# A change to a kernel

A Trainium2 kernel in Tile for eight cores. Each change is traced through the code before it is run; then its result is given, and at the end why.

## The inputs

From the reference program:

~~~python
D_MODEL = 1024
BATCH = 1
SEQ = 2048
DEPTH = 1
CHUNK = 64
QBLOCK = 128
HEAD_DIM = 64
MIX_WIDTH = D_MODEL
A_HEADS = 4
A_WIDTH = A_HEADS * 2 * HEAD_DIM
B_HEADS = 8
B_WIDTH = B_HEADS * HEAD_DIM
IN_WIDTH = 6 * 512
D_FF = ((8 * D_MODEL // 3 + 255) // 256) * 256
PLE_DIM = 256
ROPE_THETA = 10000.0
LN_EPS = 1e-5
DEEPNORM_ALPHA = (2.0 * DEPTH) ** 0.25
DEEPNORM_BETA = (8.0 * DEPTH) ** -0.25
kernel_name = "hymba_diff_stickbreak_deepnorm_encoder"
_first_inputs = setup_float32
_narrow_inputs = setup_float32
~~~

The reference program's inputs, by name, type and shape, before any split over the cores:

~~~text
x: bfloat16 [1, 2048, 1024]
p: bfloat16 [1, 1, 2048, 256]
ln_emb_g: bfloat16 [1024]
ln_emb_b: bfloat16 [1024]
w_in: bfloat16 [1, 1024, 3072]
lam_q1: bfloat16 [1, 64]
lam_k1: bfloat16 [1, 64]
lam_q2: bfloat16 [1, 64]
lam_k2: bfloat16 [1, 64]
subln_g: bfloat16 [1, 128]
w_out: bfloat16 [1, 1024, 1024]
ln1_g: bfloat16 [1, 1024]
ln1_b: bfloat16 [1, 1024]
w_ffn_gate: bfloat16 [1, 1024, 2816]
w_ffn_up: bfloat16 [1, 1024, 2816]
w_ffn_down: bfloat16 [1, 2816, 1024]
ln2_g: bfloat16 [1, 1024]
ln2_b: bfloat16 [1, 1024]
w_ple_gate: bfloat16 [1, 1024, 1024]
b_ple_gate: bfloat16 [1, 1024]
w_ple_proj: bfloat16 [1, 256, 1024]
ln3_g: bfloat16 [1, 1024]
ln3_b: bfloat16 [1, 1024]
~~~

## The kernel

This version passes the check below.

~~~python
import numpy as np
import ml_dtypes
from concourse import mybir
import concourse.bass as bass
BF = mybir.dt.bfloat16
F16 = mybir.dt.float16
F32 = mybir.dt.float32
ACT = mybir.ActivationFunctionType
ALU = mybir.AluOpType
AX = mybir.AxisListType
ENG = mybir.EngineType
ALPHA = 2.0 ** 0.25
EPS = 1e-5
GROUPS = [list(range(8))]
NEG = -1e30
def input_shard_spec():
    return {}
def _consts():
    P = 128
    ident = np.eye(P)
    rot = np.zeros((P, P))
    for d in range(32):
        rot[64 + d + 32, 64 + d] = -1.0
        rot[64 + d, 64 + d + 32] = 1.0
    kk, qq = np.meshgrid(np.arange(P), np.arange(P), indexing="ij")
    strict = np.where(kk >= qq, NEG, 0.0)
    mq = np.zeros((P, P))
    mq[64, 0:64] = NEG
    mk = np.zeros((P, P))
    mk[64, 64:128] = 1.0
    cb = np.concatenate([ident, rot, strict, mq, mk], axis=1).astype(ml_dtypes.bfloat16)
    ntri = np.where(kk >= qq, -1.0, 0.0)
    sel = np.zeros((16, 16))
    for b in range(16):
        sel[b, 0:b] = 1.0
    ch = np.concatenate([ntri, np.broadcast_to(sel.reshape(1, -1), (P, 256))], axis=1).astype(np.float16)
    ksel = np.zeros((64, 2048))
    for b in range(16):
        ksel[b, b * 128:(b + 1) * 128] = -1.0
        ksel[32 + b, b * 128:(b + 1) * 128] = -1.0
    inv = (1.0 / (np.float32(10000.0) ** (np.arange(0, 64, 2, dtype=np.float32) / np.float32(64)))).astype(np.float32)
    ang = np.arange(2048, dtype=np.float32)[:, None] * inv[None, :]
    ang = np.concatenate([ang, ang], axis=-1).T
    cs = np.stack([np.cos(ang), np.sin(ang)], axis=1)
    return cb, ch, ksel.astype(ml_dtypes.bfloat16), cs.astype(ml_dtypes.bfloat16)
def _merge(*gens):
    state = [[g, n, 0] for g, n in gens]
    while state:
        s = min(state, key=lambda s: (s[2] + 0.5) / s[1])
        try:
            next(s[0])
            s[2] += 1
        except StopIteration:
            state.remove(s)
def _run(gen):
    for _ in gen:
        pass
def kernel(tc, ins, outs):
    nc = tc.nc
    with tc.manual_schedule(engines={ENG.PE, ENG.Activation, ENG.DVE, ENG.Pool, ENG.SP}):
        _body(tc, nc, ins, outs[0])
def _body(tc, nc, ins, out):
    cb_np, ch_np, ks_np, cs_np = _consts()
    cb_d = nc.inline_tensor(cb_np, name="cst_b")
    ch_d = nc.inline_tensor(ch_np, name="cst_h")
    ks_d = nc.inline_tensor(ks_np, name="cst_ks")
    cs_d = nc.inline_tensor(cs_np, name="cst_cs")
    with (
        tc.sbuf_pool(name="cp", bufs=1) as cp,
        tc.sbuf_pool(name="sm", bufs=2) as sm,
        tc.sbuf_pool(name="wa", bufs=1, side="right") as wa,
        tc.psum_pool(name="pp", bufs=6) as pp,
        tc.psum_pool(name="pa", bufs=1) as pa,
    ):
        wb_cm = tc.sbuf_pool(name="wb", bufs=1, side="right")
        wb = wb_cm.__enter__()
        wk_cm = tc.sbuf_pool(name="wk", bufs=3, side="right")
        wk = wk_cm.__enter__()
        hp_cm = tc.sbuf_pool(name="hp", bufs=1, side="right")
        hp = hp_cm.__enter__()
        rp_cm = tc.sbuf_pool(name="rp", bufs=2, side="right")
        rp = rp_cm.__enter__()
        hq_cm = tc.sbuf_pool(name="hq", bufs=1)
        hq = hq_cm.__enter__()
        def bank():
            return pp.tile([128, 512], F32, name="s", tag="s")
        def bankb():
            return pp.tile([128, 8, 128], BF, name="sb", tag="s")
        def acc(j):
            return pa.tile([128, 512], F32, name=f"acc{j}")
        def load(t, src):
            nc.sync.dma_start(out=t, in_=src)
        def flat(name):
            return ins[name][0, :] if len(ins[name].shape) == 2 else ins[name][:]
        def bcast(t, name):
            load(t, flat(name).rearrange("(o n) -> o n", o=1).partition_broadcast(128))
            return t
        cb = cp.tile([128, 5, 128], BF, name="cb")
        nc.scalar.dma_start(out=cb[:].rearrange("p a b -> p (a b)"), in_=cb_d[:, :])
        ident, rotm, smask, mqm, mkm = (cb[:, i] for i in range(5))
        PN = (("ln_emb_g", 8), ("ln_emb_b", 8), ("ln1_g", 8), ("ln1_b", 8), ("ln2_g", 8), ("ln2_b", 8), ("subln_g", 1))
        pcb = cp.tile([128, 49], BF, name="pcb")
        pcf = cp.tile([128, 49], F32, name="pcf")
        cols = {}
        o = 0
        for n, w in PN:
            cols[n] = pcf[:, o:o + w]
            if o < 16:
                nc.scalar.dma_start(out=pcb[:, o:o + w], in_=flat(n).rearrange("(k p) -> p k", p=128))
            o += w
        pid = nc.sync.partition_id()
        xs = [hq.tile([128, 1024], BF, name=f"x{t}") for t in range(2)]
        for t in range(2):
            load(xs[t][:], ins["x"][0, bass.ds(pid * 128 + t * 1024, 128), :])
        wi = hp.tile([128, 8, 448], BF, name="wi")
        wv = ins["w_in"][0].rearrange("(k p) n -> p k n", p=128)
        for o, s, w in ((0, pid * 64 + 1536, 64), (64, pid * 64, 64), (128, pid * 64 + 2048, 64), (192, pid * 64 + 512, 64)):
            load(wi[:, :, o:o + w], wv[:, :, bass.ds(s, w)])
        K4 = wa.tile([128, 4, 2048], BF, name="K4")
        KA, KB, QA, QB = (K4[:, i] for i in range(4))
        cs = hq.tile([128, 2, 2048], BF, name="cs")
        ch = wb.tile([128, 384], F16, name="ch")
        ntri = ch[:, 0:128]
        mhalf = cp.tile([128, 4], F32, name="mhalf")
        nc.gpsimd.memset(mhalf[:], -0.5)
        warm = sm.tile([128, 1], F32, name="warm", bufs=1)
        nc.scalar.activation(warm[:], mhalf[:, 0:1], ACT.Softplus)
        dum = hq.tile([128, 512], BF, name="dum")
        nc.vector.memset(dum[:], 0.0)
        def spin(n):
            ps = bank()
            for _ in range(n):
                nc.tensor.matmul(ps[:], lhsT=dum[:, 0:128], rhs=dum[:], start=True, stop=True)
        def ln_stat(y, js, st):
            for j in js:
                nc.vector.bn_stats(out=st[:, j, :], in_=y[:, j * 512:(j + 1) * 512])
        def ln_rs(st):
            mv = sm.tile([128, 2], F32, name="mv")
            nc.vector.bn_aggr(out=mv[:], in_=st[:].rearrange("p a b -> p (a b)"))
            rs = sm.tile([128, 1], F32, name="rs")
            nc.gpsimd.tensor_scalar(out=rs[:], in0=mv[:, 1:2], scalar1=EPS, scalar2=None, op0=ALU.add)
            nc.gpsimd.tensor_tensor(out=rs[:], in0=rs[:], in1=mhalf[:, 0:1], op=ALU.pow)
            return mv, rs
        def ln_apply(y, mv, rs, pool, name):
            xh = pool.tile([128, 1024], BF, name=name)
            for j in range(2):
                sl = slice(j * 512, (j + 1) * 512)
                nc.vector.tensor_scalar(out=xh[:, sl], in0=y[:, sl], scalar1=mv[:, 0:1], scalar2=rs[:], op0=ALU.subtract, op1=ALU.mult)
            return xh
        def new_st():
            return sm.tile([128, 2, 6], F32, name="st")
        def transposed(xh, dsts, g, b):
            for h in range(2):
                ps = bankb()
                for k in range(4):
                    kt = h * 4 + k
                    nc.tensor.transpose(ps[:, k], xh[:, kt * 128:(kt + 1) * 128], ident)
                for k in range(4):
                    kt = h * 4 + k
                    if h == 0:
                        nc.vector.tensor_scalar(out=dsts[h][:, k, :], in0=ps[:, k], scalar1=g[:, kt:kt + 1], scalar2=b[:, kt:kt + 1], op0=ALU.mult, op1=ALU.add)
                    else:
                        nc.scalar.activation(dsts[h][:, k, :], ps[:, k], ACT.Identity, bias=b[:, kt:kt + 1], scale=g[:, kt:kt + 1])
        xhs, has, hos = [], [], []
        for t in range(2):
            hos.append([hq.tile([128, 4, 128], BF, name=f"ho{t}{h}") for h in range(2)])
            has.append([hp.tile([128, 8, 4, 128], BF, name=f"ha{t}{h}") for h in range(2)])
        def view(a):
            return a[:].rearrange("p r k f -> p r (k f)")
        spin(8)
        def after_send(ap):
            nc.gpsimd.memset(ap, 0.0)
        with tc.collective(replica_groups=GROUPS, shared_outs=[view(a) for h in has for a in h], sems=4) as cc:
            for t in range(2):
                st = new_st()
                ln_stat(xs[t], (0, 1), st)
                mv, rs = ln_rs(st)
                xhs.append(ln_apply(xs[t], mv, rs, hq, f"xh{t}"))
                if t == 0:
                    nc.vector.tensor_copy(pcf[:, 0:16], pcb[:, 0:16])
                transposed(xhs[t], hos[t], cols["ln_emb_g"], cols["ln_emb_b"])
                for h in range(2):
                    inc = cc.remote_dma_broadcast_einops(view(has[t][h]), hos[t][h][:].rearrange("p k f -> p (k f)"),
                                                         remote_sem=cc.sems[2 * t + h], repeat="R p f -> S p R f")
                spin(8)
                if t == 0:
                    after_send(cs[64:128, 0, 0:1])
                    after_send(wi[:, 0, 256:257])
            for i in range(4):
                cc.wait_inc(cc.sems[i], inc, acquire=[view(has[i // 2][i % 2])])
        for j in range(2):
            load(cs[64:128, j, 0:1024], cs_d[:, j, 0:1024])
        for o, s, w in ((256, pid * 64 + 2560, 64), (320, (pid // 2) * 128 + 1024, 128)):
            load(wi[:, :, o:o + w], wv[:, :, bass.ds(s, w)])
        after_send(cs[64:128, 0, 1024:1025])
        for j in range(2):
            load(cs[64:128, j, 1024:2048], cs_d[:, j, 1024:2048])
        after_send(KB[64:128, 0:1])
        load(KB[64:128, :], ks_d[:, :])
        load(ch[:], ch_d[:, :])
        o = 0
        for n, w in PN:
            if o >= 16:
                load(pcb[:, o:o + w], flat(n).rearrange("(k p) -> p k", p=128))
            o += w
        bcs = hq.tile([128, 2, 1024], BF, name="bcs")
        bcast(bcs[:, 0], "ln_emb_g")
        bcast(bcs[:, 1], "ln_emb_b")
        bc1 = cp.tile([128, 2, 1024], BF, name="bc1")
        bcast(bc1[:, 0], "ln1_g")
        bcast(bc1[:, 1], "ln1_b")
        lams = sm.tile([128, 4, 64], BF, name="lams", bufs=1)
        for i, n in enumerate(("lam_q1", "lam_k1", "lam_q2", "lam_k2")):
            load(lams[:, i], ins[n][0:1, :].partition_broadcast(128))
        nc.gpsimd.memset(KA[0:64, :], 0.0)
        nc.gpsimd.memset(KA[0:1, :], 1.0)
        c2 = wb.tile([128, 16, 128], BF, name="c2")
        nc.gpsimd.memset(c2[:], 0.0)
        V = wb.tile([128, 16, 193], BF, name="V")
        nc.gpsimd.memset(V[:, :, 192:193], 1.0)
        def resid(r, xh, g, b):
            nc.gpsimd.tensor_tensor(out=r[:], in0=xh[:], in1=g, op=ALU.mult)
            nc.gpsimd.tensor_tensor(out=r[:], in0=r[:], in1=b, op=ALU.add)
            return r
        hres = [cp.tile([128, 1024], BF, name=f"hres{t}") for t in range(2)]
        def qk_mm(ps, c, qk, kts):
            r0 = (c % 2) * 4
            for kt in kts:
                nc.tensor.matmul(ps[:], lhsT=wi[:, kt, qk * 128:qk * 128 + 128], rhs=has[c // 2][kt // 4][:, r0:r0 + 4, kt % 4, :],
                                 start=(kt == 0), stop=(kt == 7))
        def qk_out(ps, c, qk):
            sl = slice(c * 512, (c + 1) * 512)
            tmp = rp.tile([128, 512], BF, name="qkraw", bufs=4)
            nc.scalar.activation(tmp[:], ps[:], ACT.Copy, scale=0.125 if qk == 0 else 1.0)
            nc.gpsimd.tensor_copy((QB, KB)[qk][0:64, sl], tmp[0:64, :])
            t1 = rp.tile([128, 512], BF, name="ropet1")
            nc.vector.tensor_tensor(out=t1[64:128, :], in0=tmp[64:128, :], in1=cs[64:128, 0, sl], op=ALU.mult)
            return tmp, t1
        def qk_rope(tmp, t1, c, qk):
            sl = slice(c * 512, (c + 1) * 512)
            rp_ = bank()
            nc.tensor.matmul(rp_[:], lhsT=rotm, rhs=tmp[:], start=True, stop=True)
            t2 = rp.tile([128, 512], BF, name="ropet2")
            nc.vector.tensor_tensor(out=t2[64:128, :], in0=rp_[64:128, :], in1=cs[64:128, 1, sl], op=ALU.mult)
            nc.vector.tensor_tensor(out=(QA, KA)[qk][64:128, sl], in0=t1[64:128, :], in1=t2[64:128, :], op=ALU.add)
        def qk_second():
            late = []
            for c in (2, 3):
                for qk in range(2):
                    ps = acc(qk)
                    qk_mm(ps, c, qk, range(0, 4))
                    yield
                    qk_mm(ps, c, qk, range(4, 8))
                    late.append((*qk_out(ps, c, qk), c, qk))
                    if len(late) > 1:
                        qk_rope(*late.pop(0))
                    yield
            yield
            while late:
                qk_rope(*late.pop(0))
        def v_block(blk):
            t, r = blk // 8, blk % 8
            ps = acc(blk % 2)
            for kt in range(8):
                nc.tensor.matmul(ps[:, 0:192], lhsT=has[t][kt // 4][:, r, kt % 4, :], rhs=wi[:, kt, 256:448], start=(kt == 0), stop=(kt == 7))
            nc.scalar.activation(V[:, blk, 0:192], ps[:, 0:192], ACT.Copy)
        sps = [(wa if c == 3 else wb).tile([128, 4 * c + 4, 512], F16, name=f"sp{c}") for c in range(4)]
        mp = wb.tile([128, 16, 4], F32, name="mp")
        def pass1(c):
            nb = 4 * c + 4
            mx = [(4 * c + qi, pc) for qi in range(4) for pc in range(c + 1)]
            sp = sps[c]
            for b0 in range(0, nb, 2):
                post = []
                for b in (b0, b0 + 1):
                    i = b - 4 * c
                    off = max(0, i) * 128
                    z = bank()
                    nc.tensor.matmul(z[:, off:512], lhsT=KB[0:64, b * 128:(b + 1) * 128], rhs=QB[0:64, c * 512 + off:(c + 1) * 512], start=True, stop=True)
                    qb, pc = mx[b]
                    n = min(512, (qb + 1) * 128 - pc * 512)
                    s = bank()
                    diag = pc == qb // 4
                    nc.tensor.matmul(s[:, 0:n], lhsT=QA[64:128, qb * 128:(qb + 1) * 128], rhs=KA[64:128, pc * 512:pc * 512 + n], start=True, stop=not diag)
                    if diag:
                        nc.tensor.matmul(s[:, n - 128:n], lhsT=mqm[64:128, :], rhs=mkm[64:128, :], start=False, stop=True)
                    post.append((b, i, off, z, qb, pc, n, s))
                for b, i, off, z, qb, pc, n, s in post:
                    nc.scalar.activation(sp[:, b, off:512], z[:, off:512], ACT.Softplus)
                    if i >= 0:
                        nc.gpsimd.affine_select(out=sp[:, b, off:off + 128], in_=sp[:, b, off:off + 128], pattern=[[1, 128]],
                                                compare_op=ALU.is_gt, fill=0.0, base=0, channel_multiplier=-1)
                    nc.vector.tensor_reduce(out=mp[:, qb, pc:pc + 1], in_=s[:, 0:n], axis=AX.X, op=ALU.max)
                yield
        def carry(c):
            sp = sps[c]
            cps = bank()
            for qi in range(4):
                qb = 4 * c + qi
                b0 = min(1, qb)
                for b in range(b0, qb + 1):
                    nc.tensor.matmul(cps[:, qi * 16:qi * 16 + 16], lhsT=sp[:, b, qi * 128:(qi + 1) * 128],
                                     rhs=ch[:, 128 + b * 16:144 + b * 16], start=(b == b0), stop=(b == qb))
                if qi % 2:
                    yield
            m = sm.tile([128, 4], F32, name="mrow")
            cc_ = slice(4 * c, 4 * c + 4)
            nc.vector.tensor_reduce(out=m[:], in_=mp[:, cc_, 0:c + 1], axis=AX.X, op=ALU.max)
            nc.vector.tensor_scalar(out=c2[:, cc_, 0:1].rearrange("p a o -> p (a o)"), in0=m[:], scalar1=-1.0, scalar2=None, op0=ALU.mult)
            cv = cps[:, 0:64].rearrange("p (a m) -> p a m", m=16)
            nc.vector.tensor_copy(c2[:, cc_, 64:80], cv)
            nc.vector.tensor_tensor(out=c2[:, cc_, 96:112], in0=cv, in1=c2[:, cc_, 64:80], op=ALU.subtract)
            yield
            mt = bankb()
            for qi in range(4):
                nc.tensor.transpose(mt[:, qi], c2[:, 4 * c + qi], ident)
            sl = slice(c * 512, (c + 1) * 512)
            mtf = mt[:, 0:4].rearrange("p a b -> p (a b)")
            nc.vector.tensor_copy(QA[0:64, sl], mtf[0:64, :])
            nc.vector.tensor_copy(QB[64:128, sl], mtf[64:128, :])
            yield
        send = [wb.tile([128, 8, 192], BF, name=f"send{t}") for t in range(2)]
        recvb = [cp.tile([128, 8, 192], BF, name=f"recv{t}") for t in range(2)]
        pend = []
        accs = {}
        def pv():
            c, b, pT, aT = pend.pop(0)
            if b == 0:
                accs[c] = [acc(j) for j in range(2)]
            i = b - 4 * c
            for qi in range(max(0, i), 4):
                a = accs[c][qi // 2]
                o = (qi % 2) * 256
                last = b == 4 * c + qi
                nc.tensor.matmul(a[:, o + 64:o + 193], lhsT=pT[:, qi * 128:(qi + 1) * 128], rhs=V[:, b, 64:193],
                                 start=(b == 0 and qi % 2 == 0), stop=last, skip_group_check=True)
                nc.tensor.matmul(a[:, o:o + 64], lhsT=aT[:, qi * 128:(qi + 1) * 128], rhs=V[:, b, 0:64],
                                 start=False, stop=last, skip_group_check=True)
            for j in range(2):
                if b == 4 * c + 2 * j + 1:
                    t, d = c // 2, (4 * c + 2 * j) % 8
                    a = accs[c][j][:].rearrange("p (q f) -> p q f", q=2)
                    rl = sm.tile([128, 2, 1], F32, name="rl")
                    nc.vector.reciprocal(rl[:], a[:, :, 192:193])
                    nc.vector.tensor_tensor(out=send[t][:, d:d + 2, 64:192], in0=a[:, :, 64:192], in1=rl[:].broadcast_to([128, 2, 128]), op=ALU.mult)
                    nc.vector.tensor_copy(send[t][:, d:d + 2, 0:64], a[:, :, 0:64])
        def pass2(c):
            nb = 4 * c + 4
            sp = sps[c]
            for b in range(nb):
                i = b - 4 * c
                off = max(0, i) * 128
                qs = slice(c * 512 + off, (c + 1) * 512)
                ks = slice(b * 128, (b + 1) * 128)
                S = bank()
                nc.tensor.matmul(S[:, off:512], lhsT=KA[:, ks], rhs=QA[:, qs], start=True, stop=True)
                Es = bank()
                nc.tensor.matmul(Es[:, off:512], lhsT=KB[:, ks], rhs=QB[:, qs], start=True, stop=False)
                nc.tensor.matmul(Es[:, off:512], lhsT=ntri, rhs=sp[:, b, off:512], start=False, stop=(i < 0))
                if i >= 0:
                    nc.tensor.matmul(Es[:, off:off + 128], lhsT=ident, rhs=smask, start=False, stop=True)
                pT = wk.tile([128, 512], BF, name="pT")
                aT = wk.tile([128, 512], BF, name="aT")
                nc.scalar.activation(pT[:, off:512], S[:, off:512], ACT.Exp)
                if i >= 0:
                    nc.vector.memset(pT[64:128, off:off + 64], 0.0)
                nc.scalar.activation(aT[:, off:512], Es[:, off:512], ACT.Exp)
                pend.append((c, b, pT, aT))
                if len(pend) > 1:
                    pv()
                yield
        def exchange(t):
            with tc.collective(replica_groups=GROUPS, shared_outs=[recvb[t][:]], sems=1) as cc:
                (recv,) = cc.sems
                inc = cc.remote_dma_broadcast_einops(recvb[t][:], send[t][:], remote_sem=recv, rearrange="R p S f -> S p R f")
                cc.wait_inc(recv, inc, acquire=[recvb[t][:]])
        pss = [acc(0), acc(1), bank(), bank()]
        for kts in (range(0, 4), range(4, 8)):
            for n in range(4):
                qk_mm(pss[n], n // 2, n % 2, kts)
                if kts[0]:
                    pss[n] = (*qk_out(pss[n], n // 2, n % 2), n // 2, n % 2)
                    if n:
                        qk_rope(*pss[n - 1])
        v_block(0)
        qk_rope(*pss[3])
        for blk in (1, 2, 3):
            v_block(blk)
        gu = {}
        def load_gu(g, view_):
            n = min(512, 2816 - g * 512)
            for j, w in enumerate(("w_ffn_gate", "w_ffn_up")):
                load(view_[:, j, :, 0:n], ins[w][0, :, g * 512:g * 512 + n].rearrange("(k p) n -> p k n", p=128))
            gu[g] = view_
        pools = {}
        def open_pool(name, **kw):
            pools[name] = tc.sbuf_pool(name=name, bufs=1, **kw)
            return pools[name].__enter__()
        def close_pool(name):
            pools.pop(name).__exit__(None, None, None)
        wga = []
        def p1():
            late = []
            for c in range(4):
                for k, _ in enumerate(pass1(c)):
                    yield
                    if k >= 1 and late:
                        try:
                            next(late[0])
                        except StopIteration:
                            late.pop(0)
                if c < 3:
                    late.append(carry(c))
                if c in (1, 2):
                    resid(hres[c - 1], xhs[c - 1], bcs[:, 0], bcs[:, 1])
                if c == 2:
                    hq_cm.__exit__(None, None, None)
                    wga.append(open_pool("wga"))
                    for g in range(3):
                        load_gu(g, wga[0].tile([128, 2, 8, 512], BF, name=f"gu{g}"))
            for g in late:
                _run(g)
        first = p1()
        def some(n):
            for _ in range(n):
                next(first)
                yield
        _merge((qk_second(), 9), (some(6), 6))
        def vs():
            for blk in range(4, 13):
                v_block(blk)
                yield
        _merge((vs(), 9), (first, 14))
        nc.scalar.activation(warm[:], mhalf[:, 0:1], ACT.Exp)
        g3 = carry(3)
        next(g3)
        next(g3)
        v_block(13)
        next(g3)
        lexp = cp.tile([128, 2], F32, name="lexp")
        for i in range(2):
            pr = sm.tile([128, 64], F32, name="lpr")
            nc.vector.tensor_tensor(out=pr[:], in0=lams[:, 2 * i], in1=lams[:, 2 * i + 1], op=ALU.mult)
            nc.vector.tensor_reduce(out=lexp[:, i:i + 1], in_=pr[:], axis=AX.X, op=ALU.add)
        v_block(14)
        _run(g3)
        v_block(15)
        nlam = cp.tile([128, 1], F32, name="nlam")
        nc.scalar.activation(lexp[:], lexp[:], ACT.Exp)
        nc.vector.tensor_scalar(out=nlam[:], in0=lexp[:, 1:2], scalar1=lexp[:, 0:1], scalar2=-0.2, op0=ALU.subtract, op1=ALU.add)
        nc.vector.tensor_copy(pcf[:, 16:49], pcb[:, 16:49])
        sg = cp.tile([128, 1], F32, name="sg")
        nc.vector.tensor_scalar(out=sg[:], in0=cols["subln_g"], scalar1=0.8, scalar2=None, op0=ALU.mult)
        rp_cm.__exit__(None, None, None)
        hp_cm.__exit__(None, None, None)
        wgt = open_pool("wgb")
        tp = open_pool("tp")
        wo = wgt.tile([128, 8, 1024], BF, name="wo")
        for k in range(0, 8, 4):
            load(wo[:, k:k + 4], ins["w_out"][0, k * 128:(k + 4) * 128, :].rearrange("(k p) n -> p k n", p=128))
        load_gu(3, wgt.tile([128, 2, 8, 512], BF, name="gu3"))
        def resid_add(pss_, r):
            y = tp.tile([128, 1024], F32, name="y", bufs=2)
            st = new_st()
            for j in range(2):
                sl = slice(j * 512, (j + 1) * 512)
                nc.vector.scalar_tensor_tensor(out=y[:, sl], in0=r[:, sl], scalar=ALPHA, in1=pss_[j][:], op0=ALU.mult, op1=ALU.add)
                ln_stat(y, (j,), st)
            return (y, *ln_rs(st))
        def combine(t):
            rv = recvb[t][:].rearrange("p (h m) f -> p h m f", m=2)
            d = tp.tile([128, 4, 128], F32, name="d")
            nc.vector.scalar_tensor_tensor(out=d[:], in0=rv[:, :, 1, 64:192], scalar=nlam[:], in1=rv[:, :, 0, 64:192], op0=ALU.mult, op1=ALU.add)
            ma = tp.tile([128, 8, 128], BF, name="ma")
            sq = tp.tile([128, 4, 128], F32, name="sq", tag="y", bufs=2)
            nc.vector.tensor_tensor(out=sq[:], in0=d[:], in1=d[:], op=ALU.mult)
            ss = sm.tile([128, 4], F32, name="ss")
            nc.vector.tensor_reduce(out=ss[:], in_=sq[:], axis=AX.X, op=ALU.add)
            nc.gpsimd.tensor_scalar(out=ss[:], in0=ss[:], scalar1=1.0 / 128, scalar2=EPS, op0=ALU.mult, op1=ALU.add)
            nc.gpsimd.tensor_tensor(out=ss[:], in0=ss[:], in1=mhalf[:], op=ALU.pow)
            nc.vector.tensor_copy(ma[:, 4:8].rearrange("p a (b c) -> p (a b) c", c=64), recvb[t][:, :, 0:64])
            nc.vector.tensor_tensor(out=ma[:, 0:4], in0=d[:], in1=ss[:].rearrange("p (a o) -> p a o", o=1).broadcast_to([128, 4, 128]), op=ALU.mult)
            return ma
        def out_proj(t, ma):
            mT = tp.tile([128, 8, 128], BF, name="mT", tag="hT", bufs=3)
            for h in (1, 0):
                ps = bankb()
                for k in range(4):
                    nc.tensor.transpose(ps[:, k], ma[:, h * 4 + k], ident)
                if h == 0:
                    nc.vector.tensor_scalar(out=mT[:, 0:4], in0=ps[:, 0:4], scalar1=sg[:], scalar2=None, op0=ALU.mult)
                else:
                    nc.scalar.activation(mT[:, 4:8], ps[:, 0:4], ACT.Copy)
            ac = [bank() for j in range(2)]
            for j in range(2):
                for k, kt in enumerate((4, 5, 6, 7, 0, 1, 2, 3)):
                    nc.tensor.matmul(ac[j][:], lhsT=mT[:, kt], rhs=wo[:, kt, j * 512:(j + 1) * 512], start=(k == 0), stop=(k == 7))
            return resid_add(ac, hres[t])
        def new_hT():
            return tp.tile([128, 8, 128], BF, name="hT", bufs=3)
        def to_hT(xh, g, b):
            hT = new_hT()
            transposed(xh, [hT[:, 0:4], hT[:, 4:8]], g, b)
            return hT
        r1 = [cp.tile([128, 1024], BF, name=f"r1{t}") for t in range(2)]
        r2 = [cp.tile([128, 1024], BF, name=f"r2{t}", tag=f"hres{t}") for t in range(2)]
        _run(pass2(3))
        p = pass2(2)
        next(p)
        load_gu(4, wa.tile([128, 2, 8, 512], BF, name="gu4", tag="sp3"))
        _run(p)
        p = pass2(1)
        next(p)
        exchange(1)
        for _ in range(4):
            next(p)
        ma1 = combine(1)
        _run(p)
        pv()
        y1, mv1, rs1 = out_proj(1, ma1)
        x1 = ln_apply(y1, mv1, rs1, sm, "xh_d")
        _run(pass2(0))
        pv()
        exchange(0)
        h1 = to_hT(x1, cols["ln1_g"], cols["ln1_b"])
        wk_cm.__exit__(None, None, None)
        wb_cm.__exit__(None, None, None)
        nc.scalar.activation(warm[:], mhalf[:, 0:1], ACT.Silu)
        dn = open_pool("dn", side="right")
        bpl = dn.tile([128, 1024], BF, name="bpl")
        one0 = dn.tile([128, 128], BF, name="one0")
        ptok = dn.tile([128, 2, 256], BF, name="ptok")
        pw = dn.tile([128, 2, 1024], BF, name="pw")
        wdA = wa.tile([128, 8, 1024], BF, name="wdA", tag="K4")
        wdB = dn.tile([128, 10, 1024], BF, name="wdB")
        gu5 = dn.tile([128, 2, 8, 256], BF, name="gu5")
        def wdn(f):
            return wdA[:, f] if f < 8 else wdB[:, f - 8] if f < 18 else wdC[:, f - 18]
        def gate_up(hT, gT, gs):
            for g in gs:
                nt = min(4, 22 - g * 4)
                gp, up = bank(), bank()
                for dst, j in ((gp, 0), (up, 1)):
                    for f in range(nt):
                        for kt in range(8):
                            nc.tensor.matmul(dst[:, f * 128:(f + 1) * 128], lhsT=gu[g][:, j, kt, f * 128:(f + 1) * 128], rhs=hT[:, kt],
                                             start=(kt == 0), stop=(kt == 7))
                sl = dn.tile([128, 512], BF, name="silu", bufs=2)
                nc.scalar.activation(sl[:, 0:nt * 128], gp[:, 0:nt * 128], ACT.Silu)
                nc.vector.tensor_tensor(out=gT[:, g * 4:g * 4 + nt].rearrange("p a b -> p (a b)"), in0=sl[:, 0:nt * 128], in1=up[:, 0:nt * 128], op=ALU.mult)
        def new_gT():
            return dn.tile([128, 22, 128], BF, name="gT")
        def down(gT, r):
            ac = [acc(j) for j in range(2)]
            for j in range(2):
                for f in range(22):
                    nc.tensor.matmul(ac[j][:], lhsT=gT[:, f], rhs=wdn(f)[:, j * 512:(j + 1) * 512], start=(f == 0), stop=(f == 21))
            return resid_add(ac, r)
        gT1 = new_gT()
        gate_up(h1, gT1, (0,))
        resid(r1[1], x1, bc1[:, 0], bc1[:, 1])
        ma0 = combine(0)
        def load_dn(view_, k0, n, gate=True):
            if gate:
                nc.gpsimd.tensor_copy(view_[:, 0, 0:1], recvb[0][:, 0, 0:1])
            load(view_, ins["w_ffn_down"][0, k0 * 128:(k0 + n) * 128, :].rearrange("(k p) n -> p k n", p=128))
        for j in range(2):
            nc.gpsimd.tensor_copy(gu5[:, j, 0, 0:1], recvb[0][:, 0, 0:1])
        load_gu(5, gu5)
        for k in (0, 4):
            load_dn(wdA[:, k:k + 4], k, 4)
        for k in (0, 5):
            load_dn(wdB[:, k:k + 5], 8 + k, 5)
        gate_up(h1, gT1, (1, 2))
        y0, mv0, rs0 = out_proj(0, ma0)
        wo2 = wgt.tile([128, 8192], BF, name="wo2", tag="wo")
        wdC = wo2[:, 0:4096].rearrange("p (k n) -> p k n", n=1024)
        load_dn(wdC, 18, 4, gate=False)
        bc23 = wo2[:, 4096:8192].rearrange("p (a n) -> p a n", a=4)
        for i, n in enumerate(("ln2_g", "ln2_b", "ln3_g", "ln3_b")):
            bcast(bc23[:, i], n)
        x0 = ln_apply(y0, mv0, rs0, sm, "xh_d")
        gate_up(h1, gT1, (3,))
        h0 = to_hT(x0, cols["ln1_g"], cols["ln1_b"])
        gate_up(h1, gT1, (4, 5))
        resid(r1[0], x0, bc1[:, 0], bc1[:, 1])
        nc.gpsimd.memset(bpl[:], 0.0)
        load(bpl[0:1, :], ins["b_ple_gate"][0:1, :])
        nc.gpsimd.memset(one0[:], 0.0)
        nc.gpsimd.memset(one0[0:1, :], 1.0)
        for t in range(2):
            load(ptok[:, t], ins["p"][0, 0, bass.ds(pid * 128 + t * 1024, 128), :])
        load(pw[:], ins["w_ple_proj"][0].rearrange("(k p) n -> p k n", p=128))
        nc.gpsimd.tensor_scalar(out=pw[:], in0=pw[:], scalar1=0.5, scalar2=None, op0=ALU.mult)
        y1, mv1, rs1 = down(gT1, r1[1])
        gT0 = new_gT()
        gate_up(h0, gT0, (0,))
        x1 = ln_apply(y1, mv1, rs1, sm, "xh_d")
        gate_up(h0, gT0, (1,))
        plg = wga[0].tile([128, 8, 1024], BF, name="plg", tag="gu0")
        load(plg[:], ins["w_ple_gate"][0].rearrange("(k p) n -> p k n", p=128))
        h1 = to_hT(x1, cols["ln2_g"], cols["ln2_b"])
        resid(r2[1], x1, bc23[:, 0], bc23[:, 1])
        pps = bankb()
        pT = sm.tile([128, 4, 128], BF, name="pTt", bufs=1)
        for k in range(4):
            nc.tensor.transpose(pps[:, k], ptok[:, k // 2, (k % 2) * 128:(k % 2) * 128 + 128], ident)
        nc.scalar.activation(pT[:], pps[:, 0:4], ACT.Copy)
        gate_up(h0, gT0, (2, 3, 4, 5))
        def ple_mm(t, hT, banks):
            for j in range(2):
                js = slice(j * 512, (j + 1) * 512)
                gp, ep = banks[2 * j](), banks[2 * j + 1]()
                for k in range(2):
                    nc.tensor.matmul(ep[:], lhsT=pT[:, t * 2 + k], rhs=pw[:, k, js], start=(k == 0), stop=(k == 1))
                nc.tensor.matmul(gp[:], lhsT=one0[:], rhs=bpl[:, js], start=True, stop=False)
                for kt in range(8):
                    nc.tensor.matmul(gp[:], lhsT=hT[:, kt], rhs=plg[:, kt, js], start=False, stop=(kt == 7))
                yield gp, ep
        def ple_y(gps, r):
            y = tp.tile([128, 1024], F32, name="y", bufs=2)
            st = new_st()
            for j in range(2):
                js = slice(j * 512, (j + 1) * 512)
                gp, ep = gps[j]
                th = dn.tile([128, 512], BF, name="th", bufs=2)
                nc.scalar.activation(th[:], gp[:], ACT.Tanh, scale=0.5)
                ge_ = tp.tile([128, 512], F32, name="gate_e", tag="d")
                nc.vector.scalar_tensor_tensor(out=ge_[:], in0=th[:], scalar=1.0, in1=ep[:], op0=ALU.add, op1=ALU.mult)
                nc.vector.scalar_tensor_tensor(out=y[:, js], in0=r[:, js], scalar=ALPHA, in1=ge_[:], op0=ALU.mult, op1=ALU.add)
                ln_stat(y, (j,), st)
            return (y, *ln_rs(st))
        def gather(t, o, ev, halves, make):
            with tc.collective(replica_groups=GROUPS, shared_outs=[ev[:, 0], ev[:, 1]], sems=2) as cc:
                for j in range(2):
                    js = slice(j * 512, (j + 1) * 512)
                    make(j, js)
                    inc = cc.remote_dma_broadcast_einops(ev[:, j], o[:, js], remote_sem=cc.sems[j], repeat="R p f -> S p R f")
                for j in range(2):
                    cc.wait_inc(cc.sems[j], inc, acquire=[ev[:, j]])
            for j in range(2):
                load(out[0, t * 1024:(t + 1) * 1024, j * 512:(j + 1) * 512].rearrange("(r p) d -> p r d", p=128), ev[:, j])
        def finish(t, y, mv, rs):
            o = tp.tile([128, 1024], BF, name="o", tag="ma")
            ev = wga[0].tile([128, 2, 8, 512], BF, name=f"ev{t}", tag=f"gu{1 + t}")
            if t:
                nmr = sm.tile([128, 1], F32, name="nmr")
                nc.vector.scalar_tensor_tensor(out=nmr[:], in0=mv[:, 0:1], scalar=-1.0, in1=rs[:], op0=ALU.mult, op1=ALU.mult)
                def make(j, js):
                    xo = sm.tile([128, 512], BF, name="xo")
                    nc.scalar.activation(xo[:], y[:, js], ACT.Identity, bias=nmr[:], scale=rs[:])
                    nc.vector.tensor_tensor(out=xo[:], in0=xo[:], in1=bc23[:, 2, js], op=ALU.mult)
                    nc.vector.tensor_tensor(out=o[:, js], in0=xo[:], in1=bc23[:, 3, js], op=ALU.add)
            else:
                for j in range(2):
                    js = slice(j * 512, (j + 1) * 512)
                    nc.vector.scalar_tensor_tensor(out=y[:, js], in0=y[:, js], scalar=mv[:, 0:1], in1=bc23[:, 2, js], op0=ALU.subtract, op1=ALU.mult)
                def make(j, js):
                    nc.vector.scalar_tensor_tensor(out=o[:, js], in0=y[:, js], scalar=rs[:], in1=bc23[:, 3, js], op0=ALU.mult, op1=ALU.add)
            gather(t, o, ev, 2, make)
        y0, mv0, rs0 = down(gT0, r1[0])
        x0 = ln_apply(y0, mv0, rs0, sm, "xh_d")
        gps1 = list(ple_mm(1, h1, [bank] * 4))
        h0 = to_hT(x0, cols["ln2_g"], cols["ln2_b"])
        resid(r2[0], x0, bc23[:, 0], bc23[:, 1])
        yl, mvl, rsl = ple_y(gps1, r2[1])
        gps0 = list(ple_mm(0, h0, [lambda: acc(0), lambda: acc(1), bank, bank]))
        finish(1, yl, mvl, rsl)
        yl, mvl, rsl = ple_y(gps0, r2[0])
        finish(0, yl, mvl, rsl)
        close_pool("dn")
        close_pool("tp")
        close_pool("wgb")
        close_pool("wga")
~~~

## The check

Each version is built for the chip and then run in the instruction-level simulator with its race detector on. The run must end, and the outputs must be finite and agree with the reference within bounds. A version can fail by a data race, a semaphore race, a deadlock, NaN or inf, wrong values, a read of memory that it has not written, or a refusal by the build. The simulator fills memory that was never written with NaN and refuses most reads of bytes that still belong to an earlier tile. Tile gives a tile its slot at its first write; tiles of one tag take their slots in the order in which the code first writes them, while other ready work may be reordered; a deadlock over slots is found when the kernel is built. The race detector takes semaphore waits and drains, with what follows from them, as order. Queue order serves between TensorE's matmuls and transposes, except in the row-tile case below; on another engine it does not order a compute instruction's write after an earlier compute instruction's read, whatever the distance. It also counts as data races, when nothing orders them, two engines on one PSUM bank and 32-partition quadrant, reads included; two matmuls from different row tiles of one tiling mode into one bank and quadrant; and two Pool instructions in which different Q7 cores both read or both write the same 16 partitions, the cores being counted from each operand's start partition. A wait on an engine's compute instruction covers its earlier compute instructions. Most reads of SBUF or PSUM bytes last written under another tensor's name are refused, padding included.

## Change 1, to the kernel above

~~~diff
--- before.py
+++ after.py
@@ -2,6 +2,7 @@
 import ml_dtypes
 from concourse import mybir
 import concourse.bass as bass
+from concourse.libnrt import PhysicalAddress, get_dma_mask_from_physical, logical_to_physical_core_id
 BF = mybir.dt.bfloat16
 F16 = mybir.dt.float16
 F32 = mybir.dt.float32
@@ -630,19 +631,22 @@
                 nc.vector.scalar_tensor_tensor(out=y[:, js], in0=r[:, js], scalar=ALPHA, in1=ge_[:], op0=ALU.mult, op1=ALU.add)
                 ln_stat(y, (j,), st)
             return (y, *ln_rs(st))
-        def gather(t, o, ev, halves, make):
-            with tc.collective(replica_groups=GROUPS, shared_outs=[ev[:, 0], ev[:, 1]], sems=2) as cc:
-                for j in range(2):
-                    js = slice(j * 512, (j + 1) * 512)
-                    make(j, js)
-                    inc = cc.remote_dma_broadcast_einops(ev[:, j], o[:, js], remote_sem=cc.sems[j], repeat="R p f -> S p R f")
-                for j in range(2):
-                    cc.wait_inc(cc.sems[j], inc, acquire=[ev[:, j]])
-            for j in range(2):
-                load(out[0, t * 1024:(t + 1) * 1024, j * 512:(j + 1) * 512].rearrange("(r p) d -> p r d", p=128), ev[:, j])
-        def finish(t, y, mv, rs):
+        evs = [wga[0].tile([128, 2, 8, 512], BF, name=f"ev{t}", tag=f"gu{1 + t}") for t in range(2)]
+        for e in evs:
+            nc.vector.memset(e[:], 0.0)
+        def to_first(cc, sem, dst, src):
+            for arm in tc.SwitchCoreId([ENG.Pool]):
+                rank = arm.logical % 8
+                base = arm.logical - rank
+                phys = [logical_to_physical_core_id(base + r, arm.node_id_4, trn_type="TRN2") for r in range(8)]
+                masks = [get_dma_mask_from_physical(p_, phys[0]) for p_ in phys]
+                pa_ = PhysicalAddress.from_phys(phys[0], node_id=arm.node_id_4)
+                cc.remote_dma(dst[:, rank], src, remote_sem=sem, pid=pa_.pnc, routing_id=pa_.rid, dma_engine_mask=masks[rank])
+                if rank == 0:
+                    cc.wait_inc(sem, sum(bin(m_).count("1") for m_ in masks), acquire=[dst])
+        def finish(cc, t, y, mv, rs):
             o = tp.tile([128, 1024], BF, name="o", tag="ma")
-            ev = wga[0].tile([128, 2, 8, 512], BF, name=f"ev{t}", tag=f"gu{1 + t}")
+            ev = evs[t]
             if t:
                 nmr = sm.tile([128, 1], F32, name="nmr")
                 nc.vector.scalar_tensor_tensor(out=nmr[:], in0=mv[:, 0:1], scalar=-1.0, in1=rs[:], op0=ALU.mult, op1=ALU.mult)
@@ -657,17 +661,22 @@
                     nc.vector.scalar_tensor_tensor(out=y[:, js], in0=y[:, js], scalar=mv[:, 0:1], in1=bc23[:, 2, js], op0=ALU.subtract, op1=ALU.mult)
                 def make(j, js):
                     nc.vector.scalar_tensor_tensor(out=o[:, js], in0=y[:, js], scalar=rs[:], in1=bc23[:, 3, js], op0=ALU.mult, op1=ALU.add)
-            gather(t, o, ev, 2, make)
+            for j in range(2):
+                js = slice(j * 512, (j + 1) * 512)
+                make(j, js)
+                to_first(cc, cc.sems[2 * t + j], ev[:, j], o[:, js])
+                load(out[0, t * 1024:(t + 1) * 1024, js].rearrange("(r p) d -> p r d", p=128), ev[:, j])
         y0, mv0, rs0 = down(gT0, r1[0])
         x0 = ln_apply(y0, mv0, rs0, sm, "xh_d")
         gps1 = list(ple_mm(1, h1, [bank] * 4))
         h0 = to_hT(x0, cols["ln2_g"], cols["ln2_b"])
         resid(r2[0], x0, bc23[:, 0], bc23[:, 1])
-        yl, mvl, rsl = ple_y(gps1, r2[1])
-        gps0 = list(ple_mm(0, h0, [lambda: acc(0), lambda: acc(1), bank, bank]))
-        finish(1, yl, mvl, rsl)
-        yl, mvl, rsl = ple_y(gps0, r2[0])
-        finish(0, yl, mvl, rsl)
+        with tc.collective(replica_groups=GROUPS, shared_outs=[e[:, j] for e in evs for j in range(2)], sems=4) as cc:
+            yl, mvl, rsl = ple_y(gps1, r2[1])
+            gps0 = list(ple_mm(0, h0, [lambda: acc(0), lambda: acc(1), bank, bank]))
+            finish(cc, 1, yl, mvl, rsl)
+            yl, mvl, rsl = ple_y(gps0, r2[0])
+            finish(cc, 0, yl, mvl, rsl)
         close_pool("dn")
         close_pool("tp")
         close_pool("wgb")
~~~

### Trace

1. The hunks, in order.
 - Import: adds `PhysicalAddress`, `get_dma_mask_from_physical` and `logical_to_physical_core_id`.
 - `gather` goes. With it go the two `remote_dma_broadcast_einops` calls, the two `cc.wait_inc` calls on every core and the two output loads.
 - `evs`: two tiles [128, 2, 8, 512] BF, tags `gu1` and `gu2`, allocated before `down(gT0, r1[0])` and zeroed by VectorE.
 - `to_first`: one Pool arm per core. It sends [128, 512] to slot `dst[:, rank]` on `phys[0]`; the wait is in the rank 0 arm only.
 - `finish`: takes `cc`, uses `evs[t]`, and loads `out` after each half, with sems 2t+j.
 - Tail: one collective with 4 sems around both `ple_y` calls, the `ple_mm` for t=0 and both `finish` calls.

2. Slots. Does the early first write of `evs` take a slot still needed? `gu1` and `gu2` hold [128, 2, 8, 512] weights, 2·8·512·2 = 16384 bytes per partition, and `ev` has the same shape, so `wga` does not grow. The last readers of `gu[1]` and `gu[2]` are in `gate_up(h0, gT0, (1,))` and `gate_up(h0, gT0, (2, 3, 4, 5))`, both written above the memsets. The memsets wait for those matmuls, which need nothing from later VectorE work. No cycle arises.

3. The memset operand. `e[:]` is BF in SBUF, 8192 elements per partition, on VectorE. It is legal, and it covers both j and all eight rank slots. `plg` uses `gu0`, a different tag.

4. Shapes in `to_first`. For t=1, j=0, `dst` is `ev[:, 0]`, [128, 8, 512]; `dst[:, rank]` is [128, 512] and `src` is `o[:, 0:512]`. For rank 7 the last index is `dst[:, 7]`, within 8. For j=1 the source is `o[:, 512:1024]`. All agree, so nothing runs out of bounds.

5. Can a remote write reach core 0 before its memset? The memsets stand before the collective is entered, and all four slices of `evs` are in `shared_outs`. A collective's ready signals tell peers that its shared buffers may be written, so the natural order is memset, ready, remote write. The lines of `tc.collective` are left out; nothing printed shows the order missing.

6. Semaphore counts. Each j of each t has its own semaphore: 2, 3 for t=1 and 0, 1 for t=0. Eight sends reach core 0 per semaphore, one from each rank, itself included. The wait is `sum(bin(m_).count("1") for m_ in masks)`, a total over the eight senders' masks. If each selected engine posts +1, this is the full total and no subset can meet it. The Trainium skill describes each participating engine's last descriptor as a strongly ordered +1 after that engine's data, which fits; what `cc.remote_dma` posts is unprinted. No semaphore is shared between rounds.

7. Deadlock. Core 0's Pool waits for all t=1, j=0 sends before its own j=1 send, and before the Pool operations of the second `ln_rs`. The other cores run no `cc.wait_inc` in their arms, and none of their t=1 work needs data from core 0's tail beyond its ready signal, raised at entry. Core 0's own send stands before its wait in the same arm. So there is no wait cycle between cores.

8. Reuse of `o`. Both `finish` calls allocate `o` under tag `ma` with one buffer, now inside one collective. The t=0 `o` is first written in `make(0, ...)` after the two t=1 sends. The writer must wait for those sends to finish reading `o`. Tile orders a tile's release after all its accessors; how a remote send's local completion is recorded is unprinted. Earlier, a collective exit stood between the two, and that exit is gone. This remains a possible weakness, not a shown fault.

9. PSUM and PE work inside the collective. `ple_mm(0, ...)` uses two `acc` and two `bank` calls as before; the order of `ple_y(gps1)`, `ple_mm`, `finish(1)` is unchanged. Entering the collective earlier adds no access to a bank.

10. What do the loads write on core 0? After the rank 0 wait with `acquire=[dst]`, slots 0..7 hold the eight ranks' rows. `load(out[0, t * 1024:(t + 1) * 1024, js]...)` maps row r·128+p to slot r. Sender rank r handled rows `pid * 128 + t * 1024`, so core 0 gets the right output for j=0 and j=1, t=1 and t=0.

11. What do they write on core 3? Its arm has rank 3: it sends to `dst[:, 3]` with `pid=pa_.pnc` of `phys[0]`, so the bytes land in core 0's SBUF. No arm of any rank has core 3 as destination, since every arm builds `pa_` from `phys[0]`. Core 3's `evs[1]` therefore holds only `nc.vector.memset(e[:], 0.0)`. Its `load` is not inside an arm, so it runs and writes zeros to all 1024 rows of t=1; the same follows for t=0. Ranks 1 to 7 all behave this way.

12. Is NaN or an unwritten read met there? No: the memset covers every byte of both tiles, so the read is of written, finite data. The consequence is zeros, not NaN.

13. Does another line fill `out` on ranks 1 to 7? The removed broadcast, `repeat="R p f -> S p R f"`, was the only source of all ranks' data on each core, and its waits went with it. Nothing else writes `out`. `input_shard_spec` returns `{}` and no output layout is printed; the earlier version gave each core the whole result. Whether only the first core's output is compared is not printed.

14. Weighing. Slots, shapes, counts and order close on the printed lines, apart from the unprinted collective internals and the reuse of `o`. The certain effect, on every schedule, is that seven of eight cores end with an all-zero `out`. If every core's output is compared, that is finite and wrong; if only the first core's is, the version would pass. The forecast is wrong values, with a real chance of passing left for a comparison on core 0 alone.

Verdict before the run: it gives wrong values (chance of passing: 40 in 100).

### Result

The version passed the check.

## Why change 1 passed

A near version read memory that it had not written, or went out of bounds:

~~~text
concourse.bass_interp.WorkerFailure: Worker process crashed during simulation: 2 (exit code 1), 4 (exit code 1), 5 (exit code 1), 7 (exit code 1), 8 (exit code 1)
Worker 2 raised RuntimeError: Attempt to read data for sbuf tensor ev1_2873 (id: 234) accessed memory that's potentially conflicting with
- gu2_764 (line 421, id: 78)
(The other workers' errors are in this exception's `raised`, and on stderr.)
~~~

From that version to this one:

~~~diff
--- before.py
+++ after.py
@@ -633,4 +633,6 @@
             return (y, *ln_rs(st))
         evs = [wga[0].tile([128, 2, 8, 512], BF, name=f"ev{t}", tag=f"gu{1 + t}") for t in range(2)]
+        for e in evs:
+            nc.vector.memset(e[:], 0.0)
         def to_first(cc, sem, dst, src):
             for arm in tc.SwitchCoreId([ENG.Pool]):
~~~

The place most likely to break is the unconditional `load(out[0, t * 1024:(t + 1) * 1024, js].rearrange("(r p) d -> p r d", p=128), ev[:, j])`. It runs on all eight cores, while `to_first` sends only to `phys[0]`, so no send fills `evs` on the other seven. There, `nc.vector.memset(e[:], 0.0)` is the only writer, and it covers all 8192 elements per partition of each tile.

The near version lacks exactly that loop. Worker 2 stopped reading `ev1_2873` over bytes that conflict with `gu2_764`: `ev1` carries tag `gu2`, so the slot still held FFN weights. `finish(cc, 1, ...)` comes first, which fits `ev1` being the tile named. The deciding rule, that bytes of an earlier tile may not be read, comes from the check and the message.

On the first core, eight sends land per half, and `acquire=[dst]` makes the load wait for the summed mask count. The declaration holds no engine. After the arms join, the other cores' loads wait for the largest total, to which the join pads them.

The seven cores then write zeros. That this passes shows their `out` does not decide the comparison; likely only the first core's does, though no line prints it.

On a chip. No chip run of this version is shown, and a pass in the simulator leaves that open.

The trace in hindsight. Step 14 went wrong. Step 11 rightly found that every other core's tiles hold only zeros, and step 13 noted that it "is not printed" whether only the first core's output is compared. Step 14 nevertheless ranked "finite and wrong" first, taking it as likelier that all eight outputs count. The printed code pointed the other way: `to_first` builds every destination from `phys[0]`, `if rank == 0` guards the announcement, and the memset exists only so that the other cores can read their tiles.

Step 7 is also false where it says "Core 0's Pool waits for all t=1, j=0 sends before its own j=1 send". Without `block_collective=True`, `cc.wait_inc` here executes nothing and holds no engine; later accesses to `dst` wait. The conclusion of no deadlock stands.

Step 8 left the reuse of `o` as a possible weakness; the passing version has that reuse, and its run reports no race. Steps 4 and 12 hold.

To carry over. When a broadcast becomes a send to one core, check on every other core who writes the buffer that an unconditional load still reads. Settle which core's output is compared before calling zeros there wrong values.
